# A change to a kernel

A Trainium2 kernel in Tile. Each change is traced through the code before it is run; then its result is given, and at the end why.

## The inputs

From the reference program:

~~~python
D_MODEL = 1024
BATCH = 1
SEQ = 1024
DEPTH = 1
HEAD_DIM = 64
N_Q_HEADS = 8
N_KV_HEADS = 2
Q_PER_KV = N_Q_HEADS // N_KV_HEADS
ATTN_WIDTH = N_Q_HEADS * HEAD_DIM
KV_WIDTH = N_KV_HEADS * HEAD_DIM
ROPE_PAIRS = HEAD_DIM // 4
ROPE_THETA = 10000.0
Q_BLOCK = 128
POOL_WINDOWS = (2, 4, 8, 16)
N_POOL_GROUPS = len(POOL_WINDOWS)
POOL_WIDTH = D_MODEL - ATTN_WIDTH
POOL_GROUP_DIM = POOL_WIDTH // N_POOL_GROUPS
MIX_WIDTH = ATTN_WIDTH + POOL_WIDTH
IN_WIDTH = ATTN_WIDTH + 2 * KV_WIDTH + POOL_WIDTH
D_FF = ((8 * D_MODEL // 3 + 255) // 256) * 256
GRID_W = 64
EPS = 1e-6
kernel_name = "hybrid_gqa_axialrope_multiscale_pool_swiglu"
_drawn_inputs = setup_inputs
def setup_inputs(seed: int = 0) -> dict:
    key = jax.random.key(seed)
    ks = jax.random.split(key, 14)
    f32 = jnp.float32
    def nrm(k, shape, fan_in):
        return jax.random.normal(k, shape, f32) * fan_in ** -0.5
    def gain(k, shape):
        return 1.0 + 0.05 * jax.random.normal(k, shape, f32)
    res_scale = (2 * DEPTH) ** -0.5
    return {
        "x": jax.random.normal(ks[0], (BATCH, SEQ, D_MODEL), f32),
        "norm1_g": gain(ks[1], (DEPTH, D_MODEL)),
        "w_in": nrm(ks[2], (DEPTH, D_MODEL, IN_WIDTH), D_MODEL),
        "q_norm_g": gain(ks[3], (DEPTH, HEAD_DIM)),
        "k_norm_g": gain(ks[4], (DEPTH, HEAD_DIM)),
        "pool_w": nrm(ks[5], (DEPTH, N_POOL_GROUPS, POOL_GROUP_DIM, POOL_GROUP_DIM), POOL_GROUP_DIM),
        "pool_b": 0.02 * jax.random.normal(ks[6], (DEPTH, N_POOL_GROUPS, POOL_GROUP_DIM), f32),
        "pool_scale": gain(ks[7], (DEPTH, POOL_WIDTH)),
        "w_out": nrm(ks[8], (DEPTH, MIX_WIDTH, D_MODEL), MIX_WIDTH) * res_scale,
        "norm2_g": gain(ks[9], (DEPTH, D_MODEL)),
        "w_gate": nrm(ks[10], (DEPTH, D_MODEL, D_FF), D_MODEL),
        "w_up": nrm(ks[11], (DEPTH, D_MODEL, D_FF), D_MODEL),
        "w_down": nrm(ks[12], (DEPTH, D_FF, D_MODEL), D_FF) * res_scale,
    }
def setup_inputs(seed=0):
    import zlib
    import numpy as np
    out = dict(_drawn_inputs(seed))
    spreads = {}
    factors = {'q_norm_g': 8.0, 'k_norm_g': 8.0, 'pool_b': 5.816, 'pool_scale': 2.678, 'norm2_g': 3.146}
    for name, (base, spread) in spreads.items():
        noise = np.random.default_rng([zlib.crc32(name.encode()), seed]).standard_normal(out[name].shape)
        drawn = base * np.exp(spread * noise) if base else spread * noise
        out[name] = __import__('jax').numpy.asarray(drawn.astype(out[name].dtype))
    for name, factor in factors.items():
        out[name] = (out[name] * factor).astype(out[name].dtype)
    return out
~~~

## The kernel

This version passes the check below. Parts that the changes do not touch are left out, as marked.

~~~python
from contextlib import ExitStack
import numpy as np
import concourse.bass as bass
import concourse.tile as tile
from concourse import mybir
from concourse.masks import make_identity
from concourse._compat import with_exitstack
F32 = mybir.dt.float32
F32R = mybir.dt.float32r
BF16 = mybir.dt.bfloat16
I32 = mybir.dt.int32
AF = mybir.ActivationFunctionType
ALU = mybir.AluOpType
AX = mybir.AxisListType.X
P = 128
S = 1024
D = 1024
NT = S // P
NK = D // P
HD = 64
NQ = 8
NKV = 2
AW = NQ * HD
KW = NKV * HD
PW = 512
NG = 4
WINDOWS = (2, 4, 8, 16)
FF = 2816
NF = FF // P
HALF = S // 2
GRID_W = 64
THETA = 10000.0
EPS = 1e-6
PAD = 8
EDGE = NG * 2 * PAD
NCONST = EDGE + 2 * NK + 2 * NG
PARTS = NK // 2
AHEAD = 2
NSLOT = 33
NRAW = 3
K = {
# ... lines 42 to 47 left out
KORDER = (4, 5, 6, 7, 0, 1, 2, 3)
def rope_tables():
    pairs = HD // 4
    pos = np.arange(S)
    row = (pos // GRID_W).astype(np.float32)
    col = (pos % GRID_W).astype(np.float32)
    inv = np.float32(THETA) ** (-np.arange(pairs, dtype=np.float32) / np.float32(pairs))
    ar = row[:, None] * inv[None, :]
    ac = col[:, None] * inv[None, :]
    cr, sr, cc, sc = np.cos(ar), np.sin(ar), np.cos(ac), np.sin(ac)
    cos = np.concatenate([cr, cr, cc, cc], axis=1)
    sin = np.concatenate([-sr, sr, -sc, sc], axis=1)
    return np.stack([cos, sin]).astype(np.float32)
def edge_counts():
    e = np.ones((NG, 2, PAD), np.float32)
    for g, w in enumerate(WINDOWS):
        h = w // 2
        for t in range(h):
            e[g, 0, t] = 1.0 / (t + h)
        for i in range(h - 1):
            e[g, 1, i] = 1.0 / (w - 1 - i)
    return e.reshape(-1)
def columns(v):
    return np.asarray(v).reshape(-1, P).T
def halves_swapped(v):
    return np.asarray(v).reshape(2, 2, HD // 4)[:, ::-1].reshape(-1)
def head_gains(inputs):
    rows = []
    for name in ("q_norm_g", "k_norm_g"):
        g = inputs[name][0]
        rows += [np.asarray(g), halves_swapped(g)]
    return np.ascontiguousarray(np.broadcast_to(np.concatenate(rows), (P, 4 * HD)))
def pack_constants(inputs):
    rows = np.broadcast_to(edge_counts(), (P, EDGE))
    cols = [columns(inputs[n][0]) for n in ("norm1_g", "norm2_g", "pool_b", "pool_scale")]
    return np.ascontiguousarray(np.concatenate([rows] + cols, axis=1))
class Nothing:
    def __getattr__(self, name):
        return self
    def __call__(self, *args, **kwargs):
        return self
    def __getitem__(self, key):
        return self
    def __enter__(self):
        return self
    def __exit__(self, *args):
        return False
class Job:
    def __init__(self, gen, ready, rank):
        self.gen, self.ready, self.rank, self.spec, self.done = gen, ready, rank, None, False
        self.need, self.cost, self.waits = float("inf"), 0.0, []
    def advance(self):
        self.spec = next(self.gen, None)
        self.done = self.spec is None
        if isinstance(self.spec, list):
            self.waits += [(job, self.cost) for job in self.spec]
        elif not self.done:
            self.cost += self.spec[1]
class Flow:
    LATENCY = 0.15
    DMA_LATENCY = 2.2
    DMA_RATE = 280e3
    def __init__(self, ranks, engines="ADG"):
        self.ranks, self.all, self.work = ranks, [], 0.0
        self.now = 0.0
        self.free = dict.fromkeys(engines, 0.0)
        self.jobs = []
        self.wire = 0.0
        self.held = {}
    def start(self, job):
        while isinstance(job.spec, list):
            if not all(d.done for d in job.spec):
                return float("inf")
            job.ready = max([job.ready] + [d.ready for d in job.spec])
            job.advance()
        return float("inf") if job.done else max(self.free[job.spec[0]], job.ready)
    def issue(self, limit):
        best, first = None, (float("inf"),)
# ... lines 126 to 131 left out
        at = first[-1]
# ... lines 133 to 139 left out
    def pump(self):
        while self.issue(self.now):
            pass
    def add(self, gen, after=None):
        rank = self.ranks[len(self.all)] if self.ranks else 0.0
        job = Job(gen, self.now + self.LATENCY if after is None else after, rank)
        self.all.append(job)
        job.advance()
        self.jobs.append(job)
        return job
    def finish(self, jobs):
        for job in jobs:
            while not job.done:
                if not self.issue(float("inf")) and not job.done:
                    raise RuntimeError("a job waits for one that is never issued")
            self.now = max(self.now, job.ready)
    def tensor(self, cost, *jobs):
        self.pump()
        self.finish(jobs)
        for job in jobs:
            job.need = min(job.need, self.work)
        self.now += cost
        self.work += cost
    def claim(self, name, count):
        held = self.held.setdefault(name, [])
        if len(held) >= count:
            jobs = [j for j in held if j is not None]
            job = min(jobs, key=lambda j: (not j.done, j.ready))
            self.finish([job])
            for j in (job, jobs[0]):
                j.need = min(j.need, self.work)
            held.remove(job)
        held.append(None)
    def roomier(self, a, b, count):
        def free(name):
            held = self.held.setdefault(name, [])
            if len(held) < count:
                return False, 0.0
            return min(((not j.done, j.ready) for j in held if j is not None), default=(True, float("inf")))
        return min(a, b, key=free)
    def hold(self, name, job):
        held = self.held[name]
        held[held.index(None)] = job
    def needs(self):
        for job in reversed(self.all):
            for other, before in job.waits:
                other.need = min(other.need, job.need - (job.cost - before))
        return [job.need - job.cost for job in self.all]
    def load(self, size, after=0.0):
        self.wire = max(self.wire, after) + size / self.DMA_RATE
        return self.wire + self.DMA_LATENCY
    def quicker(self, *ways):
        return min(ways, key=lambda w: self.free[w[0]] + w[1])
def act(n, extra=0.0):
    return "A", 0.1 + 0.00084 * n + extra
def dve(n):
    return "D", 0.07 + 0.00104 * n
def dve_fast(n):
    return "D", 0.07 + 0.00056 * n
def pool(n):
    return "G", 0.1 + 0.00215 * n
def pool_scale(n):
    return "G", 0.1 + 0.00098 * n
# ... lines 203 to 207 left out
):
    nc = tc.nc
    def sb(stack, name, bufs=1, side=None):
        return stack.enter_context(tc.tile_pool(name=name, bufs=bufs, side=side, reuse_waits="tile"))
# ... lines 212 to 214 left out
    ps1 = ctx.enter_context(tc.tile_pool(name="ps1", bufs=4, space=bass.MemoryType.PSUM))
    pairs = ExitStack()
    ps2 = pairs.enter_context(tc.tile_pool(name="ps2", bufs=2, space=bass.MemoryType.PSUM))
    const = sb(ctx, "const")
    small = sb(ctx, "small", bufs=2)
    ident = const.tile([P, P], F32, name="ident")
    if not isinstance(nc, Nothing):
        make_identity(nc, ident)
    warm = const.tile([P, 1], F32, name="warm")
    nc.vector.memset(warm, 0.0)
    nc.scalar.activation(warm, warm, AF.Exp)
    pk = const.tile([P, NCONST], F32, name="pk")
# ... lines 227 to 230 left out
    PASSES = ((0, 0), (0, 1), (1, 0))
    flow = Flow(ranks)
    def bank(dt=F32):
        flow.claim("b1", 4)
        return ps1.tile([P, 512], dt, tag="b1", name="b1")
    def bank2(dt=F32):
        flow.claim("b2", 2)
        return ps2.tile([P, 1024], dt, tag="b2", name="b2")
    def split(hi, lo, src, n, both=False):
        way = flow.quicker(act(n), dve_fast(n), pool_scale(n)) if both else act(n)
        yield way
        if way[0] == "A":
            nc.scalar.activation(hi, src, AF.Copy)
        elif way[0] == "D":
            nc.vector.tensor_copy(hi, src)
        else:
            nc.gpsimd.tensor_scalar(hi, src, 1.0, 1.0, op0=ALU.mult, op1=ALU.mult)
        if both:
            yield from combine(n, lo, src, hi.bitcast(F32), ALU.subtract)
        else:
            yield dve(n)
            nc.vector.tensor_tensor(lo, src, hi.bitcast(F32), op=ALU.subtract)
    def combine(n, dst, a, b, op):
        way = flow.quicker(dve(n), pool(n))
        yield way
        (nc.gpsimd if way[0] == "G" else nc.vector).tensor_tensor(dst, a, b, op=op)
    def rstd(ssq, count, n, r):
        ms = small.tile([P, n], F32, tag=f"ms{n}", name="ms")
        i = small.tile([P, n], I32, tag=f"ri{n}", name="ri")
        a = small.tile([P, n], F32, tag=f"ra{n}", name="ra")
# ... lines 261 to 274 left out
    qp = qp_pool.tile([P, NT, D], F32, name="qp")
    wk = sb(ctx, "wk", bufs=NSLOT)
    rawp = sb(ctx, "raw", bufs=NRAW)
    keys, values = ExitStack(), ExitStack()
    held = sb(values, "vv", side="right")
    vv = held.tile([P, NT, NKV, 2, HD], F32R, name="vv")
    identr = held.tile([P, P], F32R, name="identr")
    nc.vector.tensor_copy(identr, ident)
    fold = held.tile([P, 2, P], F32R, name="fold")
# ... lines 284 to 286 left out
    kT = sb(keys, "kT").tile([P, NKV, 2, S], F32R, name="kT")
    def work(dt=F32, n=D):
        return wk.tile([P, n], dt, tag="wk", name="wk")
    readers = []
    def fetch(view, src, n=D):
        raw = rawp.tile([P, n], F32, tag="raw", name="raw")
        nc.sync.dma_start(view(raw), src)
        old = readers[-NRAW] if len(readers) >= NRAW else None
        readers.append(None)
        after = 0.0 if old is None else old.ready
        return raw, flow.load(P * n * 4, after), len(readers) - 1
    def consume(token, job):
        readers[token] = job
        return job
    hs = [[[work(F32R) for _ in range(NK // 2)] for _ in range(2)] for _ in range(2)]
    def hT(a, k, c0, n):
        h, c = divmod(c0, HALF)
        o = (k % 2) * HALF + c
        return hs[a][h][k // 2][:, o:o + n]
# ... lines 306 to 321 left out
    def load_x(ts, pieces=1):
        n = D // pieces
        for t in ts:
            for i in range(pieces):
                nc.sync.dma_start(qp[:, t, i * n:(i + 1) * n], x2d[t * P:(t + 1) * P, i * n:(i + 1) * n])
                at = flow.load(P * n * 4)
                for k in range(i * n // P, (i + 1) * n // P):
                    x_at[t, k] = at
    rx = const.tile([P, NT], F32, name="rx")
    ssq1 = const.tile([P, NT], F32, name="ssq1")
    rx_job, x_turned = {}, {}
    def stats_x(ts):
        def squares():
            for t in ts:
                yield act(D, 0.1)
                nc.scalar.activation(work(), qp[:, t, :], AF.Square, accum_out=ssq1[:, t:t + 1])
            c = slice(ts[0], ts[-1] + 1)
            yield from rstd(ssq1[:, c], D, len(ts), rx[:, c])
        job = flow.add(squares(), max(x_at[t, NK - 1] for t in ts))
        for t in ts:
            rx_job[t] = job
# ... lines 343 to 345 left out
        def evacuate(hi, lo, pt, k):
            yield act(n, 0.05)
            nc.scalar.activation(hi, pt[:, :n], AF.Copy, scale=g1[:, k:k + 1])
            yield dve(n)
            nc.vector.scalar_tensor_tensor(lo, pt[:, :n], g1[:, k:k + 1], hi.bitcast(F32), op0=ALU.mult, op1=ALU.subtract)
# ... lines 351 to 372 left out
        def evacuate():
            r = rx[:, t:t + 1]
            yield [rx_job[t]]
            yield act(KW, 0.1)
            nc.scalar.activation(qp[:, t, AW:AW + KW], pk[:, 0:KW], AF.Copy, scale=r)
            pv = pk[:, KW:2 * KW].rearrange("p (h d) -> p h d", d=HD)
            hi, lo = vv[:, t, :, 0, :], vv[:, t, :, 1, :]
            yield act(KW, 0.1)
            nc.scalar.activation(hi, pv, AF.Copy, scale=r)
            yield dve(KW)
            nc.vector.scalar_tensor_tensor(lo, pv, r, hi.bitcast(F32), op0=ALU.mult, op1=ALU.subtract)
# ... lines 384 to 386 left out
    tabs = {}
    def tables(raw, gb):
        src = raw.rearrange("p (j t d) -> p j t d", j=2, d=HD)
        for i, sc in ((1, 1.0), (0, HD ** -0.5)):
            r = work().rearrange("p (j t d) -> p j t d", j=2, d=HD)
            for j in range(2):
                yield dve(512)
                nc.vector.scalar_tensor_tensor(
                    r[:, j], src[:, j], sc, gb[:, i, j, :].unsqueeze(1).to_broadcast([P, NT, HD]),
                    op0=ALU.mult, op1=ALU.mult)
            tabs[i] = r
    def load_tables():
        gb = work(n=4 * HD).rearrange("p (i j d) -> p i j d", i=2, d=HD)
        nc.sync.dma_start(gb.rearrange("p i j d -> p (i j d)"), gains)
        raw, at, tok = fetch(lambda v: v.rearrange("p (j t d) -> p j t d", j=2, d=HD), rope.rearrange("j (t p) d -> p j t d", p=P))
        return consume(tok, flow.add(tables(raw, gb), at))
    def swap_mult(dst, src, table, heads):
        q5 = src.rearrange("p (h r s e) -> p h r s e", r=2, s=2, e=E4)
        t5 = dst.rearrange("p (h r s e) -> p h r s e", r=2, s=2, e=E4)
        B = table.rearrange("p (r s e) -> p r s e", r=2, s=2)
        for s in range(2):
            yield from combine(
                heads * HD // 2, t5[:, :, :, s, :], q5[:, :, :, 1 - s, :],
                B[:, :, s, :].unsqueeze(1).to_broadcast([P, heads, 2, E4]), ALU.mult)
    def k_finish(t0, n):
        yield [kv_job[t] for t in range(t0, t0 + n)]
        ts = slice(t0, t0 + n)
        part = lambda i: qp[:, ts, AW + i * KW:AW + (i + 1) * KW]
        raw, sq, qn, t1 = (part(i) for i in range(4))
        h4 = lambda v: v.rearrange("p t (h d) -> p t h d", d=HD)
        m = n * NKV
        ssq = small.tile([P, m], F32, tag="hs", name="hs")
        r = small.tile([P, m], F32, tag="hr", name="hr")
# ... lines 420 to 427 left out
        B = tabs[1][:, 1, ts, :].rearrange("p t (r s e) -> p t r s e", r=2, s=2)
# ... lines 429 to 449 left out
            def evacuate(t, pt):
                yield act(512)
                nc.scalar.activation(
                    kT.rearrange("p h c s -> p (h c) s")[:, :, t * P:(t + 1) * P],
                    pt.bitcast(F32).rearrange("p (j s) -> p j s", s=P), AF.Copy)
# ... lines 455 to 458 left out
    def hv(v):
        return v.rearrange("p (h d) -> p h d", d=HD)
    def q_tile(t):
# ... lines 462 to 469 left out
        raw = qp[:, t, 0:AW]
        if t % 2 == 0:
            q_sums[t // 2] = [small.tile([P, 2, NQ], F32, tag=g, name=g) for g in ("qs", "qr")]
        ssq, r = q_sums[t // 2]
        def scaled():
            yield act(AW, 0.05)
            nc.scalar.activation(raw, pq, AF.Copy, scale=rx[:, t:t + 1])
            yield act(AW)
            nc.scalar.activation(pq, raw, AF.Square)
            yield dve(AW)
            nc.vector.tensor_reduce(ssq[:, t % 2], hv(pq), axis=AX, op=ALU.add)
        first = flow.add(scaled())
# ... lines 482 to 485 left out
            def root():
                yield [job for _, job in both]
                flat = lambda v: v.rearrange("p t h -> p (t h)")
                yield from rstd(flat(ssq), HD, 2 * NQ, flat(r))
# ... lines 490 to 492 left out
        yield
    def q_rotate(t, r, first):
        dst = qp[:, t, 0:AW]
        yield [first]
        w = work()
        qn, tmp = w[:, 0:AW], w[:, AW:D]
        yield from combine(AW, hv(qn), hv(dst), r.unsqueeze(2).to_broadcast([P, NQ, HD]), ALU.mult)
        yield from combine(AW, hv(dst), hv(qn), tabs[0][:, 0, t, :].unsqueeze(1).to_broadcast([P, NQ, HD]), ALU.mult)
        yield from swap_mult(tmp, qn, tabs[0][:, 1, t, :], NQ)
        yield from combine(AW, dst, dst, tmp, ALU.add)
# ... lines 503 to 505 left out
    def diagonals():
        dgs, ones = work(), work(n=P)
        nc.gpsimd.memset(ones, 1.0)
        def diagonal(t):
            yield [rx_job[t]]
            yield dve(P)
            nc.vector.tensor_scalar(dgs[:, t * P:(t + 1) * P], ident, rx[:, t:t + 1], None, op0=ALU.mult)
        dg_jobs.extend(flow.add(diagonal(t)) for t in range(NT))
        return dgs, ones
    def spread_r(dgs, ones):
        rb.append(work())
        for h in range(2):
            pr = bank()
            flow.tensor(0.86, *dg_jobs[4 * h:4 * h + 4])
            nc.tensor.matmul(pr, ones, dgs[:, h * HALF:(h + 1) * HALF], start=True, stop=True)
            def evacuate(h, pr):
                yield act(HALF)
                nc.scalar.activation(rb[0][:, h * HALF:(h + 1) * HALF], pr, AF.Copy)
            rb_jobs.append(flow.add(evacuate(h, pr)))
            flow.hold("b1", rb_jobs[-1])
# ... lines 526 to 540 left out
            def evacuate(h, pu):
                yield [rb_jobs[h]]
                yield dve(HALF)
                nc.vector.tensor_tensor(u[:, PAD + h * HALF:PAD + (h + 1) * HALF], pu, rb[0][:, h * HALF:(h + 1) * HALF], op=ALU.mult)
# ... lines 545 to 549 left out
    def windows(g, u, jobs):
# ... lines 551 to 563 left out
        for s, (c0, cn) in enumerate(((0, hw), (S - hw + 1, hw - 1))):
            if cn == 0:
                continue
            ec = small.tile([P, PAD], F32, tag="ec", name="ec")
# ... lines 568 to 573 left out
        yield from split(ph, pl, pooled, S, both=True)
    def load_pw():
        raw, at, tok = fetch(lambda v: v.rearrange("p (g d) -> p g d", d=P), pool_w[0].rearrange("g c d -> c g d"), NG * P)
        pw = work(F32R)
        return pw.rearrange("p (c g d) -> p c g d", c=2, d=P), consume(tok, flow.add(split(pw[:, 0:NG * P], pw[:, NG * P:], raw, NG * P), at))
    def pool_mix(g):
        flow.tensor(0, pooled_parts[g])
        ph, pl = us.pop(g)
        for h in range(2):
# ... lines 583 to 585 left out
            for i, (a, b) in enumerate(PASSES):
                nc.tensor.matmul(py, pw[:, a, g, :], (ph, pl)[b][:, cs], start=(i == 0), stop=(i == 2))
            def evacuate(h, py):
                yield dve(HALF)
                nc.vector.tensor_scalar(
                    qp[:, 4 * h:4 * h + 4, AW + g * P:AW + (g + 1) * P], py.rearrange("p (t s) -> p t s", s=P),
                    pb[:, g:g + 1], psc[:, g:g + 1], op0=ALU.add, op1=ALU.mult)
# ... lines 593 to 595 left out
    ssq2 = const.tile([P, 2, NT], F32, name="ssq2")
    wo, qT, pn, mix, po, pts, osb, attn_job = [], {}, {}, {}, {}, {}, {}, {}
    def load_wo():
        if len(wo) == NK:
            return
        k = len(wo)
        raw, at, tok = fetch(lambda v: v, w_out2[k * P:(k + 1) * P, :])
        hi, lo = work(F32R), work(F32R)
        wo.append((hi, lo, consume(tok, flow.add(split(hi, lo, raw, D, both=True), at))))
    def prep_q(t):
        qs = work(F32R).rearrange("p (h b d) -> p h b d", h=NQ, b=2)
        def parts():
            yield [q_job[t]]
            yield from split(qs[:, :, 0, :], qs[:, :, 1, :], qp[:, t, 0:AW].rearrange("p (h d) -> p h d", d=HD), AW, both=True)
        ready = flow.add(parts())
        dst = work(F32R)
        qT[t] = [dst]
        return ready, qs, dst
    def turn_q(t):
        ready, qs, dst = prepared[t]
        pt = bank2(F32R)
        flow.tensor(0.43, ready)
        for j in range(8):
            nc.tensor.transpose(pt[:, j * P:(j + 1) * P], qs[:, j].rearrange("p c d -> p (c d)"), identr)
        def evacuate():
            yield act(1024)
            nc.scalar.activation(dst, pt.bitcast(F32), AF.Copy)
        job = flow.add(evacuate())
        qT[t].append(job)
        flow.hold("b2", job)
    def prep_mix(t):
        mix[t] = [work(F32R).rearrange("p (k s) -> p k s", s=P) for _ in range(2)]
        def parts():
            yield list(mix_ready)
            yield from split(mix[t][0][:, 4:8, :].rearrange("p g s -> p (g s)"), mix[t][1][:, 4:8, :].rearrange("p g s -> p (g s)"), qp[:, t, AW:D], PW, both=True)
        attn_job[t] = [flow.add(parts())]
    sbank = {}
    def score_part(t, kv, i):
# ... lines 634 to 643 left out
        sm = small.tile([P, 1], F32, tag="sm", name="sm", bufs=4)
        def weigh():
            nm = small.tile([P, 1], F32, tag="nm", name="nm", bufs=4)
            yield dve(S)
            nc.vector.tensor_reduce(nm, s, axis=AX, op=ALU.max, negate=True)
            yield act(S, 0.15)
            nc.scalar.activation(pe, s, AF.Exp, bias=nm, accum_out=sm)
        def normalise(first):
            yield [first]
            rs = small.tile([P, 1], F32, tag="rsm", name="rsm", bufs=4)
            yield dve(1)
            nc.vector.reciprocal(rs, sm)
            yield pool_scale(S)
            nc.gpsimd.tensor_scalar(pe, pe, rs, 1.0, op0=ALU.mult, op1=ALU.mult)
        first = flow.add(weigh())
        flow.hold("b2", first)
        pn[t, h] = pe, flow.add(normalise(first))
    def trans(t, kv, c):
        pt = bank()
        for j in range(4):
            pe, job = pn[t, 4 * kv + j]
            flow.tensor(0.107, job)
            nc.tensor.transpose(pt[:, j * P:(j + 1) * P], pe[:, c * P:(c + 1) * P], ident)
        ps = work(F32R).rearrange("p (b s) -> p b s", b=2)
        job = flow.add(split(ps[:, 0], ps[:, 1], pt, 512))
        flow.hold("b1", job)
        pts[t, kv, c] = ps, job
    def av(t, kv, c):
        if c == 0:
            po[t, kv] = bank()
        vt = vv[:, c, kv].rearrange("p c d -> p (c d)")
        ps, job = pts.pop((t, kv, c))
        flow.tensor(0.43, job)
        for b in range(2):
            nc.tensor.matmul(po[t, kv], vt, ps[:, b], start=(c == 0 and b == 0), stop=(c == NT - 1 and b == 1))
        if c == NT - 1:
            o = work(F32R).rearrange("p (b s) -> p b s", b=2)
            osb[t, kv] = o, flow.add(split(o[:, 0], o[:, 1], po[t, kv], 512))
    def folded(t, kv):
        o, job = osb.pop((t, kv))
        pf = po.pop((t, kv))
        flow.tensor(0.43, job)
        for i, (j, b) in enumerate(((0, 0), (0, 1), (1, 0), (1, 1))):
            nc.tensor.matmul(pf[:, 0:2 * P], fold[:, j], o[:, b].rearrange("p (i j s) -> p i j s", j=2, s=P)[:, :, j, :], start=(i == 0), stop=(i == 3))
        m = [mix[t][b][:, 2 * kv:2 * kv + 2, :].rearrange("p g s -> p (g s)") for b in range(2)]
        job = flow.add(split(m[0], m[1], pf[:, 0:2 * P], 256))
        flow.hold("b1", job)
        attn_job[t].append(job)
    x2_job = {}
    class OutProj:
        def __init__(self, t, c, rows=None):
            self.t, self.c, self.i = t, c, 0
            self.cs = slice(c * 512, (c + 1) * 512)
            self.rows = rows
        def run(self, n):
            for _ in range(min(n, NK - self.i)):
                k = KORDER[self.i]
                if self.i == 0:
                    self.py = bank()
                    if self.rows is None:
                        self.xr, at, self.tok = fetch(lambda v: v, x2d[self.t * P:(self.t + 1) * P, self.cs], 512)
                    else:
                        self.xr, self.tok = self.rows[0][:, self.cs], self.rows[2]
                j = attn_job[self.t]
                flow.tensor(0.648, wo[k][2], *(j[:1] if k >= 4 else j[1 + k // 2:2 + k // 2]))
                for i, (a, b) in enumerate(PASSES):
                    nc.tensor.matmul(self.py, mix[self.t][a][:, k, :], wo[k][b][:, self.cs], start=(self.i == 0 and i == 0), stop=(self.i == NK - 1 and i == 2))
                self.i += 1
                if self.i == NK:
                    job = flow.add(self.close())
                    flow.hold("b1", job)
                    x2_job[self.t, self.c] = consume(self.tok, flow.add(self.squares(job)))
        def close(self):
            t = self.t
            yield dve(512)
            nc.vector.tensor_tensor(qp[:, t, self.cs], self.py, self.xr, op=ALU.add)
        def squares(self, job):
            yield [job]
            yield act(512, 0.1)
            nc.scalar.activation(self.xr, qp[:, self.t, self.cs], AF.Square, accum_out=ssq2[:, self.c, self.t:self.t + 1])
    def run(gen):
        for _ in gen:
            pass
    def weave(tiles, ts=None):
        turns = turn_x(ts) if ts else None
        for i, b in enumerate([b for g in [kv_tile(t) for t in tiles] for b in [g] * NK]):
            next(b, None)
            if turns and i % len(tiles) == 0:
                next(turns, None)
    units = [(t, kv) for t in range(NT) for kv in range(NKV)]
    parts = 8 * len(units)
    made = [0]
    prepared = {}
    def score_to(p):
        while made[0] <= min(p, parts - 1):
            m = made[0]
            t, i = divmod(m, 16)
            if i == K["next_prep"] and t + 1 < NT:
                prepared[t + 1] = prep_q(t + 1)
            score_part(*units[m // 8], m % 8)
            made[0] += 1
            if i == K["next_turn"] and t + 1 < NT:
                turn_q(t + 1)
    h2, x2n, x2n_job = {}, {}, {}
    late = {}
    def open_ffn():
        late["ps"] = ctx.enter_context(tc.tile_pool(name="ps3", bufs=4, space=bass.MemoryType.PSUM))
        late["ring"] = sb(ctx, "ring", bufs=AHEAD + 1)
    def open_silu():
        late["half"] = sb(ctx, "half", bufs=7, side="right")
        late["sums"] = work()
    def any_bank():
        name = flow.roomier("b1", "b3", 4)
        flow.claim(name, 4)
        return (ps1 if name == "b1" else late["ps"]).tile([P, 512], F32, tag=name, name=name), name
    def after(jobs):
        yield jobs
    def pieces(dt=F32R):
        return work(dt).rearrange("p (b s) -> p b s", b=2)
    def split_after(t, src, *waits):
        yield list(waits)
        yield from split(t[:, 0], t[:, 1], src, 512, both=True)
    def norm_rows(t0, n):
        r = small.tile([P, n], F32, tag="hr", name="hr")
        def scales():
            yield [x2_job[t, c] for t in range(t0, t0 + n) for c in range(2)]
            sq = small.tile([P, n], F32, tag="hs", name="hs")
            yield dve(1)
            nc.vector.tensor_tensor(sq, ssq2[:, 0, t0:t0 + n], ssq2[:, 1, t0:t0 + n], op=ALU.add)
            yield from rstd(sq, D, n, r)
        def scaled(first, i):
            yield [first]
            way = flow.quicker(act(D, 0.1), dve_fast(D), pool_scale(D))
            yield way
            dst, src, sc = x2n[t0 + i], qp[:, t0 + i, :], r[:, i:i + 1]
            if way[0] == "A":
                nc.scalar.activation(dst, src, AF.Copy, scale=sc)
            elif way[0] == "D":
                nc.vector.tensor_scalar(dst, src, sc, None, op0=ALU.mult)
            else:
                nc.gpsimd.tensor_scalar(dst, src, sc, 1.0, op0=ALU.mult, op1=ALU.mult)
        first = flow.add(scales())
        for i in range(n):
            x2n[t0 + i] = work()
            x2n_job[t0 + i] = flow.add(scaled(first, i))
    def turn_h(h, k):
        pt, name = any_bank()
        for i in range(4):
            flow.tensor(0.107, x2n_job[4 * h + i])
            nc.tensor.transpose(pt[:, i * P:(i + 1) * P], x2n[4 * h + i][:, k * P:(k + 1) * P], ident)
        dst = pieces()
        def evacuate():
            yield act(512, 0.05)
            nc.scalar.activation(dst[:, 0], pt, AF.Copy, scale=g2[:, k:k + 1])
            yield dve(512)
            nc.vector.scalar_tensor_tensor(dst[:, 1], pt, g2[:, k:k + 1], dst[:, 0].bitcast(F32), op0=ALU.mult, op1=ALU.subtract)
        h2[h, k] = dst, flow.add(evacuate())
        return pt, name, h2[h, k][1]
    def spare():
        i = late.setdefault("n", 0)
        late["n"] += 1
        if i % 2 == 0:
            late["spare"] = pieces(F32)
        return late["spare"][:, i % 2]
    t_split = {}
    def sums_of(i, p12, n12, job12, p22, n22, job22):
        j = i + PARTS
        t1, t2, t3, t4 = (spare() for _ in range(4))
        a, b = h2[0, i][0], h2[0, j][0]
        f32 = lambda v: v.bitcast(F32)
        def scaled():
            yield act(512, 0.05)
            nc.scalar.activation(t3, p12, AF.Copy, scale=g2[:, i:i + 1])
        def fused(dst, pt, k, minus, *waits):
            yield list(waits)
            yield dve(512)
            nc.vector.scalar_tensor_tensor(dst, pt, g2[:, k:k + 1], minus, op0=ALU.mult, op1=ALU.subtract)
        def then(dst, x, y, op, *waits):
            yield list(waits)
            yield from combine(512, dst, x, y, op)
        j1 = flow.add(fused(t1, p12, i, f32(a[:, 0]), job12, h2[0, i][1]))
        j3 = flow.add(scaled())
        flow.hold(n12, flow.add(after([j1, j3])))
        j1 = flow.add(then(t1, t1, f32(a[:, 1]), ALU.subtract, j1))
        j2 = flow.add(fused(t2, p22, j, t1, job22, j1))
        j3 = flow.add(fused(t3, p22, j, t3, job22, j3))
        flow.hold(n22, flow.add(after([j2, j3])))
        j4 = flow.add(then(t4, f32(b[:, 0]), t2, ALU.subtract, j2, h2[0, j][1]))
        j4 = flow.add(then(t4, t4, f32(b[:, 1]), ALU.add, j4))
        earlier = [job for p in range(2 * (i // 2)) for job in t_split[p]] if i < 3 else t_split[2]
        t_split[i] = []
        for name, t, job in (("T1", t1, j1), ("T2", t2, j2), ("T3", t3, j3), ("T4", t4, j4)):
            if name == "T4" and i == PARTS - 1:
                last_sum.append((t, job, earlier))
                continue
            dst = pieces()
            h2[name, i] = dst, flow.add(split_after(dst, t, job, *earlier))
            t_split[i].append(h2[name, i][1])
    last_sum = []
    def split_last(after):
        t, job, earlier = last_sum[0]
        dst = pieces()
        h2["T4", PARTS - 1] = dst, flow.add(split_after(dst, t, job, after, *earlier))
    def moving(name, i):
        if name[0] == "T":
            return h2[name, i]
        return h2[int(name[2]) - 1, i + NK // 2 * (int(name[1]) - 1)]
    STEADY = ("A11", "S1", "A12", "S2", "S3", "S4", "A22")
    FIRST = ("A11", "A12", "A21", "A22", "A11")
    blocks = [(kind, i) for i in range(NF // 2) for kind in "gu"]
    stream = [(b, name) for b in range(len(blocks)) for name in (FIRST if b == 0 else STEADY)]
    raws, ready, done = {}, [], {}
    at_step, steps, hooks_down = [0], {}, {}
    def fetch_half(b, j):
        if b < len(blocks) and len(raws.setdefault(b, [])) == j:
            kind, p = blocks[b]
            raws[b].append(fetch(
                lambda v: v.rearrange("p (k n) -> p k n", n=2 * P),
                (w_gate2 if kind == "g" else w_up2)[j * HALF:(j + 1) * HALF, 2 * p * P:2 * (p + 1) * P].rearrange("(k p) n -> p k n", p=P)))
    def make_operand(b, name):
        for j in range(2):
            fetch_half(b, j)
        (r0, at0, tok0), (r1, at1, tok1) = raws[b]
        r = [v.rearrange("p (k n) -> p k n", n=2 * P) for v in (r0, r1)]
        tile_ = late["ring"].tile([P, 2, PARTS, P], F32R, tag="ring", name="ring")
        hi, lo = tile_[:, 0], tile_[:, 1]
        a11, a21 = r[0][:, 0:PARTS, 0:P], r[0][:, 0:PARTS, P:]
        a12, a22 = r[1][:, 0:PARTS, 0:P], r[1][:, 0:PARTS, P:]
        n = PARTS * P
        made = done.setdefault(b, {})
        def third():
            yield [made["A11"]]
            yield from combine(n, a11, a11, a21, ALU.subtract)
        if name == "S1":
            made["sub"] = flow.add(third(), max(at0, flow.now + flow.LATENCY))
        def parts():
            src = {"A11": a11, "A12": a12, "A22": a22, "S3": a11}.get(name, a21)
            if name == "S3":
                yield [made["sub"]]
            elif name == "S1":
                yield [made["sub"]]
                yield from combine(n, a21, a21, a22, ALU.add)
            elif name == "S2":
                yield [made["sub"], made["S1"]]
                yield from combine(n, a21, a22, a11, ALU.subtract)
            elif name == "S4":
                yield [made["S2"]]
                yield from combine(n, a21, a12, a21, ALU.subtract)
            yield from split(hi, lo, src, n, both=True)
        job = flow.add(parts(), max(at0, at0 if name in ("A11", "S3") else at1, flow.now + flow.LATENCY))
        made[name] = job
        if name not in ("A12", "A22"):
            consume(tok0, job)
        if name not in ("A11", "S3"):
            consume(tok1, job)
        return tile_, job
    def prepare(n):
        while len(ready) < min(n, len(stream)):
            ready.append(make_operand(*stream[len(ready)]))
    def operand(name):
        n = at_step[0]
        for h in steps.pop(name, ()):
            h()
        assert stream[n][1] == name
        prepare(n + AHEAD + 1)
        at_step[0] += 1
        return ready[n]
    def product(bank_, w, name, start=True, stop=True):
        for i in range(PARTS):
            x, job = moving(name, i)
            flow.tensor(0.64, w[1], job)
            for j, (a, b) in enumerate(PASSES):
                nc.tensor.matmul(bank_, w[0][:, a, i], x[:, b], start=(start and i == 0 and j == 0), stop=(stop and i == PARTS - 1 and j == 2))
    silu, gated, g_job, users = {}, {}, {}, []
    def emit(b, q, psum, name, plus, *waits):
        kind, p = blocks[b]
        f, h = 2 * p + int(q[0]) - 1, int(q[1]) - 1
        if kind == "g":
            s = late["half"].tile([P, HALF], F32, tag="half", name="silu")
            def first():
                yield list(waits)
                if plus is None:
                    yield act(512)
                    nc.scalar.activation(s, psum, AF.Silu)
                else:
                    yield dve(512)
                    nc.vector.tensor_tensor(s, psum, plus, op=ALU.add)
            def second(job):
                yield [job]
                if plus is not None:
                    yield act(512)
                    nc.scalar.activation(s, s, AF.Silu)
            job = flow.add(first())
            silu[q] = s, flow.add(second(job))
        else:
            if q == "11":
                hi, lo = (lambda t: (t[:, 0], t[:, 1]))(pieces())
            else:
                hi, lo = (late["half"].tile([P, HALF], F32R, tag="half", name="g") for _ in range(2))
            gated[f, h] = hi, lo
            s, sjob = silu[q]
            def first():
                yield list(waits)
                yield dve(512)
                nc.vector.tensor_tensor(psum, psum, plus, op=ALU.add)
                yield [sjob]
                yield dve(512)
                nc.vector.tensor_tensor(s, psum, s, op=ALU.mult)
            def second(job):
                yield [job]
                yield from split(hi, lo, s, 512, both=True)
            job = flow.add(first())
            g_job[f, h] = flow.add(second(job))
        flow.hold(name, job)
        return job
    def copied(dst, psum, *waits):
        def gen():
            yield list(waits)
            yield act(512)
            nc.scalar.activation(dst, psum, AF.Copy)
        return flow.add(gen())
    def added(dst, a, psum, *waits):
        def gen():
            yield list(waits)
            yield dve(512)
            nc.vector.tensor_tensor(dst, psum, a, op=ALU.add)
        return flow.add(gen())
    def block(b, hooks):
        steps.update(hooks)
        u, x = late["sums"][:, 0:HALF], late["sums"][:, HALF:]
        def bank_of(name, moving_name):
            py, held = any_bank()
            product(py, operand(name), moving_name)
            return py, held
        b1, n1 = bank_of("A11", "B11")
        j1 = copied(u, b1, *users)
        flow.hold(n1, j1)
        b5, n5 = bank_of("S1", "T1")
        b2, n2 = bank_of("A12", "B21")
        e11 = emit(b, "11", b2, n2, u, j1)
        b6, n6 = bank_of("S2", "T2")
        j2 = added(u, u, b6, e11)
        flow.hold(n6, j2)
        j3 = added(x, u, b5, j2, *users)
        flow.hold(n5, j3)
        b7, n7 = bank_of("S3", "T3")
        j4 = added(u, u, b7, j3)
        e22 = emit(b, "22", b7, n7, x, j4)
        b3, n3 = bank_of("S4", "B22")
        e12 = emit(b, "12", b3, n3, x, j3)
        b4, n4 = bank_of("A22", "T4")
        users[:] = [e22, e12, emit(b, "21", b4, n4, u, j4)]
    def plain_tile(f, h, *fills):
        py, name = any_bank()
        for i, (n, fill) in enumerate(fills):
            prepare(n + 1)
            product(py, ready[n], f"B{stream[n][1][2]}{h + 1}", start=i == 0, stop=i == 1)
            prepare(fill)
        return emit(0, f"{f + 1}{h + 1}", py, name, None)
    wd, wd_raw = {}, {}
    def fetch_wd(f):
        wd_raw[f] = fetch(lambda v: v, w_down2[f * P:(f + 1) * P, :])
    def split_wd(f, c):
        raw, at, tok = wd_raw[f]
        t = pieces()
        wd[f, c] = t, consume(tok, flow.add(split(t[:, 0], t[:, 1], raw[:, c * 512:(c + 1) * 512], 512, both=True), at))
    def down(p, last):
        rows = (4, 5, 6, 7, 0, 1, 2, 3)
        for c in range(2):
            cs = slice(c * 512, (c + 1) * 512)
            banks = {}
            parts = [(t, f) for f in ((1, 0) if c == 0 else (0, 1)) for t in rows[:2]] + [(t, f) for t in rows[2:6] for f in range(2)] + [(t, f) for f in range(2) for t in rows[6:]]
            for n, (t, f) in enumerate(parts):
                start, stop = t not in banks, t in banks
                if start:
                    banks[t] = any_bank()
                py, name = banks[t]
                w, job = wd[2 * p + f, c]
                h, o = divmod(t * P, HALF)
                flow.tensor(0.64, job, g_job[2 * p + f, h])
                for i, (a, b) in enumerate(PASSES):
                    nc.tensor.matmul(py, gated[2 * p + f, h][a][:, o:o + P], w[:, b], start=(start and i == 0), stop=(stop and i == 2))
                if stop:
                    job = added(qp[:, t, cs], qp[:, t, cs], py)
                    flow.hold(name, job)
                    if last:
                        flow.finish([job])
                        nc.sync.dma_start(out2d[t * P:(t + 1) * P, cs], qp[:, t, cs])
                if n == 13 and c == 0:
                    split_wd(2 * p + 1, 1)
                for h in hooks_down.pop((c, n), ()):
                    h()
    def take_w(i):
        g = order[i]
        wus[g] = load_w(AW + 2 * KW + g * P, P, NK)
    def at(key, step):
        return K[key].count(step)
    ordered = tc.manual_schedule(engines=None)
    ordered.__enter__()
    nc.sync.dma_start(pk, packed)
    load_x([0], K["pieces"])
    wkv = load_w(AW, 2 * KW, 4, apart=True)
    load_x(range(1, NT))
    groups = K["groups"]
    run(turn_x(groups[0]))
    kf, tab_job = [], None
    for i, ts in enumerate(groups):
# ... lines 1051 to 1054 left out
        if i == K["tables"]:
            tab_job = load_tables()
        if i > 0 and ts[0] >= 4 and not kf:
            kf.append(flow.add(k_finish(0, 4)))
        weave(ts, groups[i + 1] if i + 1 < len(groups) else None)
    kf.append(flow.add(k_finish(4, 4)))
    pw, pw_job = load_pw()
# ... lines 1062 to 1064 left out
    for i, g in enumerate(order):
        for _ in pool_group(g):
            if at("spread", step):
                spread_r(dgs, ones)
            for w in range(2):
# ... lines 1070 to 1076 left out
            if step >= K["turn_k"]:
                next(kt, None)
            if at("wq", step):
                wq = load_w(0, AW, 2)
            step += 1
    step = 0
    for t in range(NT):
        for _ in q_tile(t):
            for w in range(2):
                if K["mix"][2 + w] == step:
                    run(pool_mix(order[2 + w]))
            if at("prep_q", step):
                prepared[0] = prep_q(0)
            if at("turn_q", step):
                turn_q(0)
            for _ in range(at("wo", step)):
                load_wo()
            for _ in range(at("score", step)):
                score_to(made[0])
            step += 1
# ... lines 1097 to 1100 left out
    for s in range(parts):
        (t, kv), c = units[s // 8], s % 8
        if c == 0:
            op = OutProj(t - 1, kv) if t > 0 else None
        if s + 1 < parts:
            trans(*units[(s + 1) // 8], (s + 1) % 8)
        score_to(s + K["lead"])
        if s + K["lead"] == parts:
            keys.close()
            pairs.close()
            open_ffn()
        if c == K["fold"] and s > 8:
            folded(*units[s // 8 - 1])
        if op:
            op.run(K["out"][c])
        for _ in range(at("wo2", s)):
            load_wo()
        if c == K["mix_c"] and kv == 1 and t + 1 < NT:
            prep_mix(t + 1)
        if s == parts - K["norm"]:
            norm_rows(0, 4)
            for j in range(2):
                fetch_half(0, j)
        av(t, kv, c)
    rows = fetch(lambda v: v, x2d[(NT - 1) * P:NT * P, :])
    ops = [OutProj(NT - 1, c, rows) for c in range(2)]
    prepare(AHEAD + 1)
    for i in range(6):
        for op in ops:
            op.run(1)
        if i == 1:
            folded(*units[-1])
        if i == 0:
            norm_rows(4, 3)
        if i > 1:
            flow.hold(*turn_h(0, i - 2)[1:])
    for op in ops:
        op.run(2)
    values.close()
    open_silu()
    norm_rows(7, 1)
    for k in range(4, NK):
        flow.hold(*turn_h(0, k)[1:])
    plain_tile(0, 0, (0, 4), (1, 4))
    plain_tile(1, 0, (2, 4), (3, 4))
    turned = [turn_h(1, k) for k in range(NK)]
    for i in range(PARTS):
        sums_of(i, *turned[i], *turned[i + PARTS])
    plain_tile(1, 1, (2, 5), (3, 6))
    split_last(plain_tile(0, 1, (1, 7), (4, 7)))
    at_step[0] = len(FIRST)
    def then(f, *args):
        return lambda: f(*args)
    for i in range(NF // 2):
        b = 2 * i
        up = [then(fetch_half, b + 1, 1), then(fetch_wd, 2 * i)]
        if i > 0:
            block(b, {"A11": [then(fetch_half, b + 1, 0)], "A22": up})
        else:
            for f in up:
                f()
        block(b + 1, {"S2": [then(split_wd, 2 * i, c) for c in range(2)], "A22": [then(fetch_wd, 2 * i + 1), then(split_wd, 2 * i + 1, 0)]})
        hooks_down[0, 2] = [then(fetch_half, b + 2, 0)]
        hooks_down[0, 4] = [then(fetch_half, b + 2, 1)]
        down(i, i + 1 == NF // 2)
    flow.finish(list(flow.jobs))
    ordered.__exit__(None, None, None)
    return flow
_INS = ['x', 'w_in', 'pool_w', 'w_out', 'w_gate', 'w_up', 'w_down']
_OUTS = [((1, S, D), 'float32')]
def kernel(**inputs):
    import concourse.bacc as _bacc
    from concourse.bass_utils import run_bass_kernel_spmd as _run
    nc = _bacc.Bacc("TRN2", target_bir_lowering=False, num_devices=1)
    arrays, args = {}, []
    given = [(name, np.ascontiguousarray(inputs[name])) for name in _INS]
    given += [("packed", pack_constants(inputs)), ("gains", head_gains(inputs)), ("rope", rope_tables())]
    for name, a in given:
        arrays[f"in_{name}_dram"] = a
        args.append(nc.dram_tensor(f"in_{name}_dram", a.shape, mybir.dt.from_np(a.dtype), kind="ExternalInput").ap())
    for i, (shape, dtype) in enumerate(_OUTS):
        args.append(nc.dram_tensor(f"out_{i}_dram", shape, mybir.dt.from_np(np.dtype(dtype)), kind="ExternalOutput").ap())
    best, ranks = (float("inf"), None), None
    for _ in range(K["rehearsals"]):
        flow = block_kernel(Nothing(), *[Nothing() for _ in args], ranks)
        best = min(best, (flow.now, ranks), key=lambda b: b[0])
# ... lines 1187 to 1192 left out
~~~

## The check

Each version is built for the chip and then run in the instruction-level simulator with its race detector on. The run must end, and the outputs must be finite and agree with the reference within bounds. A version can fail by a data race, a semaphore race, a deadlock, NaN or inf, wrong values, a read of memory that it has not written, or a refusal by the build. The simulator fills memory that was never written with NaN and refuses most reads of bytes that still belong to an earlier tile. Tile gives a tile its slot at its first write; tiles of one tag take their slots in the order in which the code first writes them, while other ready work may be reordered; a deadlock over slots is found when the kernel is built.

## Change 1, to the kernel above

~~~diff
--- before.py
+++ after.py
@@ -844,6 +844,8 @@
         t, job, earlier = last_sum[0]
         dst = pieces()
         h2["T4", PARTS - 1] = dst, flow.add(split_after(dst, t, job, after, *earlier))
+    def sums_split():
+        return [h2[f"T{t}", i][1] for t in range(1, 5) for i in range(PARTS)]
     def moving(name, i):
         if name[0] == "T":
             return h2[name, i]
@@ -851,7 +853,7 @@
     STEADY = ("A11", "S1", "A12", "S2", "S3", "S4", "A22")
     FIRST = ("A11", "A12", "A21", "A22", "A11")
     blocks = [(kind, i) for i in range(NF // 2) for kind in "gu"]
-    stream = [(b, name) for b in range(len(blocks)) for name in (FIRST if b == 0 else STEADY)]
+    stream = [(b, name) for b in range(len(blocks)) for name in (FIRST if b < 2 else STEADY)]
     raws, ready, done = {}, [], {}
     at_step, steps, hooks_down = [0], {}, {}
     def fetch_half(b, j):
@@ -944,8 +946,9 @@
             s, sjob = silu[q]
             def first():
                 yield list(waits)
-                yield dve(512)
-                nc.vector.tensor_tensor(psum, psum, plus, op=ALU.add)
+                if plus is not None:
+                    yield dve(512)
+                    nc.vector.tensor_tensor(psum, psum, plus, op=ALU.add)
                 yield [sjob]
                 yield dve(512)
                 nc.vector.tensor_tensor(s, psum, s, op=ALU.mult)
@@ -993,20 +996,22 @@
         e12 = emit(b, "12", b3, n3, x, j3)
         b4, n4 = bank_of("A22", "T4")
         users[:] = [e22, e12, emit(b, "21", b4, n4, u, j4)]
-    def plain_tile(f, h, *fills):
+    def plain_tile(b, f, h, *fills):
         py, name = any_bank()
         for i, (n, fill) in enumerate(fills):
+            n, fill = n + b * len(FIRST), fill + b * len(FIRST)
             prepare(n + 1)
             product(py, ready[n], f"B{stream[n][1][2]}{h + 1}", start=i == 0, stop=i == 1)
             prepare(fill)
-        return emit(0, f"{f + 1}{h + 1}", py, name, None)
+        return emit(b, f"{f + 1}{h + 1}", py, name, None, *(sums_split() if b == 1 and f == 0 and h == 0 else ()))
     wd, wd_raw = {}, {}
     def fetch_wd(f):
         wd_raw[f] = fetch(lambda v: v, w_down2[f * P:(f + 1) * P, :])
     def split_wd(f, c):
         raw, at, tok = wd_raw[f]
         t = pieces()
-        wd[f, c] = t, consume(tok, flow.add(split(t[:, 0], t[:, 1], raw[:, c * 512:(c + 1) * 512], 512, both=True), at))
+        first = sums_split() if f < 2 and c + f < 2 else []
+        wd[f, c] = t, consume(tok, flow.add(split_after(t, raw[:, c * 512:(c + 1) * 512], *first), at))
     def down(p, last):
         rows = (4, 5, 6, 7, 0, 1, 2, 3)
         for c in range(2):
@@ -1141,14 +1146,13 @@
     norm_rows(7, 1)
     for k in range(4, NK):
         flow.hold(*turn_h(0, k)[1:])
-    plain_tile(0, 0, (0, 4), (1, 4))
-    plain_tile(1, 0, (2, 4), (3, 4))
+    plain_tile(0, 0, 0, (0, 4), (1, 4))
+    plain_tile(0, 1, 0, (2, 4), (3, 4))
     turned = [turn_h(1, k) for k in range(NK)]
     for i in range(PARTS):
         sums_of(i, *turned[i], *turned[i + PARTS])
-    plain_tile(1, 1, (2, 5), (3, 6))
-    split_last(plain_tile(0, 1, (1, 7), (4, 7)))
-    at_step[0] = len(FIRST)
+    plain_tile(0, 1, 1, (2, 5), (3, 6))
+    split_last(plain_tile(0, 0, 1, (1, 7), (4, 7)))
     def then(f, *args):
         return lambda: f(*args)
     for i in range(NF // 2):
@@ -1156,10 +1160,18 @@
         up = [then(fetch_half, b + 1, 1), then(fetch_wd, 2 * i)]
         if i > 0:
             block(b, {"A11": [then(fetch_half, b + 1, 0)], "A22": up})
+            block(b + 1, {"S2": [then(split_wd, 2 * i, c) for c in range(2)], "A22": [then(fetch_wd, 2 * i + 1), then(split_wd, 2 * i + 1, 0)]})
         else:
-            for f in up:
-                f()
-        block(b + 1, {"S2": [then(split_wd, 2 * i, c) for c in range(2)], "A22": [then(fetch_wd, 2 * i + 1), then(split_wd, 2 * i + 1, 0)]})
+            fetch_wd(0)
+            plain_tile(1, 0, 1, (0, 4), (1, 4))
+            plain_tile(1, 1, 1, (2, 4), (3, 4))
+            for c in range(2):
+                split_wd(0, c)
+            plain_tile(1, 1, 0, (2, 5), (3, 5))
+            fetch_wd(1)
+            split_wd(1, 0)
+            plain_tile(1, 0, 0, (1, 5), (4, 5))
+            at_step[0] = 2 * len(FIRST)
         hooks_down[0, 2] = [then(fetch_half, b + 2, 0)]
         hooks_down[0, 4] = [then(fetch_half, b + 2, 1)]
         down(i, i + 1 == NF // 2)
~~~

### Trace

1. The hunks in order.
 - `sums_split()` lists the split jobs of all 16 `T` tiles (tag "wk").
 - `stream` gives block 1 (`("u", 0)`) the five `FIRST` operands (tag "ring").
 - `emit` skips the add into `psum` when `plus` is None.
 - `plain_tile` takes `b` and offsets its indices by 5*b; tile (1, 0, 0) passes the `sums_split()` waits.
 - `split_wd` waits for the T splits for (0,0), (0,1) and (1,0).
 - The four calls for block 0 gain an argument, and `at_step[0] = len(FIRST)` goes.
 - Iteration i = 0 replaces `block(1, ...)` by four plain tiles in the order q = 12, 22, 21, 11, and then sets `at_step[0] = 10`.

2. Stream indices. Entries 0 to 4 are block 0 and 5 to 9 are block 1, each A11, A12, A21, A22, A11. `plain_tile(1, 0, 1, (0, 4), (1, 4))` uses entries 5 (A11 with B12) and 6 (A12 with B22). Tile (1,1,1) uses 7 (A21, B12) and 8 (A22, B22). Tile (1,1,0) uses 7 and 8 with B11 and B21. Tile (1,0,0) uses 6 (A12, B21) and 9 (A11, B11); its order is swapped but the sum is the same. `block(2)` calls `operand("A11")` with n = 10, and `stream[10]` is (2, "A11"), so the assert holds. The mathematics is right.

3. Ring, 3 slots. Entry 6 takes its slot once entry 1 has been used in tile (0,0,1). Then entries 4, 5, 6 are live. After the product of 5, `prepare(9)` makes 7 and 8, into the slots of 4 and 5, both past their last product. Entry 9 is made by `prepare(10)` after the second product of 7, which is its last. Never more than 3 are live, so the ring closes.

4. Raw, 3 slots. From rows on the order is rows, b1 halves, `fetch_wd(0)`, `fetch_wd(1)`. At `fetch_wd(1)`, `readers[-NRAW]` is the first half of b1; entry 9, its last reader, was made by `prepare(10)` inside tile (1,1,0), one line earlier. The later `fetch_half(2, 0)` meets the second half of b1 (read by 6 and 8), and `fetch_half(2, 1)` meets wd 0, whose two splits are queued. Closed.

5. Tag "wk", 33 slots. Do 16 B tiles, 16 T tiles and the rest fit? At i = 3 of `sums_of`, 16 B + 12 T + 2 spare tiles = 30, and T1, T2, T3 make 33. The last T4 piece then needs the t1/t2 spare tile, which the T1 and T2 splits release. Before, B12 would also be released around then; now B12 lives on to tile (1,1,1). T1 and T2 need nothing further, so this can proceed. After tile (1,1,1) the four B12 tiles go: 28 + 3 wd + the "11" pair + `late["sums"]` = 33. The order of first writes, T before wd before the "11" pair, is held by the new waits. This fits.

6. PSUM in `emit`. With `plus` None the multiply `nc.vector.tensor_tensor(s, psum, s, op=ALU.mult)` has one PSUM input and one SBUF input; the Trainium skill's PSUM page allows VectorE one tensor input from PSUM. `psum` was written by the 24 matmuls of the tile, start on the first and stop on the last. `flow.hold(name, job)` still gets the reading job. Legal.

7. Tag "half", `bufs=7`. Block 0 makes four `silu` tiles here, all live when block 1 starts. For the up block, q = "11" takes its pair from `pieces()` (wk), while every other q takes two "half" tiles. Do the counts fit in the new order?
 - q = 12: 4 silu + 2 = 6; the lo write reads `s`, and then silu 12 goes: 5.
 - q = 22: 5 + 2 = 7; then silu 22 goes: 6.
 - q = 21: 6 live (silu 21, silu 11 and two pairs). hi takes the 7th slot. lo is an 8th tile.

 The old order 11, 22, 12, 21 freed silu 11 first without taking a half slot: 3 silu, then 5→4, 6→5, 7→6. It peaked at exactly 7. The new order peaks at 8.

8. Which tile could free a slot for lo of 21? Silu 21 cannot: `split(hi, lo, s, 512, both=True)` ends in `combine(n, lo, src, hi.bitcast(F32), ALU.subtract)`, so the waiting instruction itself reads it. The pairs of 12 and 22 are read by `down` for rows 4 to 7 in both column passes. The second pass comes after rows 0 to 3 of the first, which read `gated[1, 0]`, the very pair that is waiting. Only silu 11 remains, and its last reader is the lo subtraction of q = 11, in the tile computed last.

9. Can q = 11 get past the waiting subtraction? Its product needs entries 6 and 9, and B11 and B21, so TensorE can run. Its next step is `nc.vector.tensor_tensor(s, psum, s, op=ALU.mult)` on VectorE. The lo subtraction of 21 goes to VectorE or GpSimd by `flow.quicker(dve(n), pool(n))`: about 0.60 against 1.20 for 512 columns, so VectorE unless it is backlogged. Job 21 carries no T waits, and its product ends before tile (1,0,0) spends 8 × 0.64 on TensorE; job 11 waits in addition for every T split. So the subtraction of 21 is normally written first. The skill's PSUM page states that the VectorE queue is strict FIFO: the multiply of 11 then stands behind a subtraction that waits for silu 11, whose release needs that multiply.

10. Two escapes remain. If the subtraction falls on GpSimd, VectorE can finish 11, provided no GpSimd piece of 11 or of its predecessors stands behind it; the wd splits queued nearby may also choose GpSimd. If the builder may move the ready multiply ahead, the cycle also opens. `tc.manual_schedule(engines=None)` encloses all this code, and the `earlier` waits, kept only to order issue, suggest that the written order is kept. The choice inside `issue` is left out, so the first escape cannot be settled from the printed lines. The modelled `Flow` has no claim on "half", so nothing in the code makes job 21 wait for job 11.

11. Remaining accesses. `gated[0, 0]` and the others are written under the keys that `down` reads, and `g_job` is set for all four. `users` is empty at `block(2)`; `late["sums"]` has its first write there, with no earlier reader. No wrong value or unwritten read appears.

12. Indices, ring, raw, wk and operands hold. The one fault is the "half" pool: the order 12, 22, 21, 11 needs eight tiles of seven, and the eighth waits for a tile freed only by work written behind it. The forecast is a deadlock over slots found at the build, with some doubt for the engine choice and reordering of step 10.

Verdict before the run: it deadlocks (chance of passing: 15 in 100).

### Result

The version deadlocked.

~~~text
DeadlockException: Deadlock detected!
Tile raw_5108 (needed by I-5109, InstDMACopy from kernel.py::293) is waiting for a slot of tag 'raw' (without tag= or offset=, a tile's tag is its name) of pool 'raw' (bufs=3); all of that tag's slots are held by raw_4930, raw_4984, raw_4995.
Tile g_4929 (needed by I-4958, InstTensorTensor from kernel.py::256) is waiting for a slot of tag 'half' of pool 'half' (bufs=7); all of that tag's slots are held by g_4841, g_4842, g_4881, g_4882, g_4928, silu_4583, silu_4616.
If the tiles on a line above must be live at the same time, raise bufs= for their tag or give some of them another tag.
  line 1200, in kernel: with tile.TileContext(nc) as tc:
~~~

## Trying a fix

Steps 7 to 9 found it: `g_4929` is lo of 21, `silu_4583` the silu 11 tile it needs; the other six slots match step 8, and `raw_5108` is likely stuck behind. This fix has tile 11 finish before 21; swapping alone is insufficient because 11 waits for T splits.

~~~diff
--- before.py
+++ after.py
@@ -1004,5 +1004,8 @@
             product(py, ready[n], f"B{stream[n][1][2]}{h + 1}", start=i == 0, stop=i == 1)
             prepare(fill)
-        return emit(b, f"{f + 1}{h + 1}", py, name, None, *(sums_split() if b == 1 and f == 0 and h == 0 else ()))
+        waits = list(g_job.values()) if b == 1 else []
+        if b == 1 and f == 0 and h == 0:
+            waits += sums_split()
+        return emit(b, f"{f + 1}{h + 1}", py, name, None, *waits)
     wd, wd_raw = {}, {}
     def fetch_wd(f):
@@ -1168,8 +1171,8 @@
             for c in range(2):
                 split_wd(0, c)
-            plain_tile(1, 1, 0, (2, 5), (3, 5))
+            plain_tile(1, 0, 0, (1, 5), (4, 5))
             fetch_wd(1)
             split_wd(1, 0)
-            plain_tile(1, 0, 0, (1, 5), (4, 5))
+            plain_tile(1, 1, 0, (2, 5), (3, 5))
             at_step[0] = 2 * len(FIRST)
         hooks_down[0, 2] = [then(fetch_half, b + 2, 0)]
~~~

Order 12, 22, 11, 21 peaks at seven half tiles, and the `g_job` waits keep each later pair behind the earlier lo reads. Entry 9 takes entry 6's ring slot, leaving 7 and 8 for 21; `fetch_wd(1)` still follows entry 9. The wk total stays 33, but the 11 pair may now precede wd (1,0). A hidden wk or raw ordering fault, or PSUM banks held longer, remains the risk. Chance of passing: 77 in 100.

The patched version passed the check.

The run confirms that this order with these waits passes; it was not run on a chip. The patch cures the fault. It orders more than the slots need: each later up tile's first multiply is issued behind every earlier pair, where for the "half" slots it was enough to put the pair of 21 behind the last read of silu 11. The swap and the waits were not tested apart, so "swapping alone is insufficient" is unproven.

## Why change 1 failed

The slots a tag needs are counted in the order in which its tiles are first written, and where the written order is kept, as inside `tc.manual_schedule(engines=None)`, the slot that a tile waits for cannot be freed by work that stands behind that tile's write on the same engine, or that depends on it. The rule is the slot rule of the check and the code. Before the change tile 11 came first: it took its pair from `pieces()` and freed a silu, so seven slots were enough.

On a chip. The build stops while the instructions are being ordered, so no program exists and nothing reaches a chip.

The trace in hindsight. Steps 7 and 8 decided it: an eighth tile for seven slots, with silu 11 released only by the last tile. The runs bear this out, since the patched version moves tile 11 ahead of 21 and peaks at seven. The 24 matmuls, the three live ring tiles and the 33 "wk" tiles hold when recounted.

One clause of step 5 is too strong: the new waits put the wd pieces and the "11" pair after the T splits, but they do not order wd against the pair. The count of 33 is the same either way.

Step 9 rested partly on an engine choice that the message does not name: it gives I-4958 as an InstTensorTensor, without the engine. Step 10 rested on the left-out lines of `issue` and on a guess about the written order. The result settles that neither escape opened, but not on which engine the waiting subtraction was. The raw line of the message was not foreseen: step 4 follows raw only as far as `fetch_half(2, 1)`, and the fetch after that likely needs work in `down` that the "half" cycle holds up.

Step 9 also notes that job 21 carries no T waits while job 11 does. Any repair that moves tile 11 ahead has to reckon with this, because the order of the calls need not be the order of the writes; the patched version passes earlier jobs from `g_job` as waits for that reason.

To carry over. When a change reorders tiles that each free one slot and take two from the same pool, recount the live slots in the new order, and check whether the tile that takes its pair from another pool still comes early enough.
